# A change to a kernel

A Trainium2 kernel in raw Bass. Each change is traced through the code before it is run; then its result is given, and at the end why.

## The inputs

From the reference program:

~~~python
D_MODEL = 1024
BATCH = 1
SEQ = 512
DEPTH = 2
D_MIX = 1024
M_HEADS = 4
M_HEAD_DIM = 96
M_WIDTH = M_HEADS * M_HEAD_DIM
M_CHUNK = 128
CONV_WIDTH = 4
A_HEADS = 6
A_NOPE = 64
A_ROPE = 32
A_QK_DIM = A_NOPE + A_ROPE
A_V_DIM = 64
A_WIDTH = A_HEADS * A_V_DIM
A_Q_RANK = 256
A_KV_RANK = 128
ROPE_THETA = 10000.0
Q_BLOCK = 128
C_GROUPS = 4
C_GROUP_DIM = 64
C_WIDTH = C_GROUPS * C_GROUP_DIM
C_CHUNK = 128
IN_SIZES = (M_WIDTH, M_WIDTH, M_WIDTH, M_WIDTH, M_HEADS, M_HEADS,
            A_Q_RANK, A_KV_RANK, A_ROPE, C_WIDTH, C_WIDTH)
D_IN = 4 * M_WIDTH + 2 * M_HEADS + A_Q_RANK + A_KV_RANK + A_ROPE + 2 * C_WIDTH
N_GROUPS = 4
EXPERTS_PER_GROUP = 8
N_EXPERTS = N_GROUPS * EXPERTS_PER_GROUP
TOP_K = 2
D_EXPERT = 256
MOE_BLOCK = 256
EPS = 1e-6
N_MEM = 256
HEAD_DIM = 64
ROT_DIM = HEAD_DIM // 4
ROPE_THETA_2 = 500000.0
NEG_INF = -1e30
N_MIXERS = 3
A_HEADS_2 = D_MODEL // HEAD_DIM
A_WIDTH_2 = A_HEADS_2 * HEAD_DIM
A_PATTERNS = ((128, 1), (512, 4), (2048, 16))
def setup_inputs(seed=0):
    out = dict(first_inputs(seed))
    for name, value in second_inputs(seed + 1).items():
        if name != "x":
            out[name + "_2"] = value
    return out
def setup_inputs(seed=0):
    import zlib
    import numpy as np
    out = dict(_drawn_inputs(seed))
    spreads = {}
    factors = {'m_conv_b': 3.65,
     'a_q_norm': 4.406,
     'a_kv_norm': 2.764,
     'a_q_head_norm': 5.742,
     'a_k_head_norm': 4.276,
     'c_v_norm': 8.0,
     'c_b_s': 2.912,
     'ffn_norm': 3.095,
     'b_group': 8.0,
     'b_expert': 5.574,
     'b_lam_q1_2': 64.0,
     'b_lam_k1_2': 64.0,
     'b_lam_q2_2': 200.0,
     'b_lam_k2_2': 8.0,
     'mem_pre_g_2': 3.049,
     'ffn_post_g_2': 3.163,
     'b_sub_g_2': 19.262}
    for name, (base, spread) in spreads.items():
        noise = np.random.default_rng([zlib.crc32(name.encode()), seed]).standard_normal(out[name].shape)
        drawn = base * np.exp(spread * noise) if base else spread * noise
        out[name] = jnp.asarray(drawn.astype(out[name].dtype))
    for name, factor in factors.items():
        out[name] = (out[name] * factor).astype(out[name].dtype)
    return out
~~~

## The kernel

This version passes the check below. Parts that the changes do not touch are left out, as marked.

~~~python
import concourse.bass as bass
from concourse import mybir
from contextlib import ExitStack
P = 128
D = 1024
S = 512
TT = S // P
KC = D // P
LAYERS = 2
BANK = 512
EPS = 1e-6
M_HEADS, M_DIM = 4, 96
M_WIDTH = M_HEADS * M_DIM
M_PAD = M_DIM + 1
CONV = 4
# ... lines 16 to 34 left out
HD = 64
# ... lines 36 to 39 left out
LAM_INIT = 0.8 - 0.6 * 2.718281828459045 ** (-0.3)
# ... lines 41 to 60 left out
def program(nc, a):
    f32, i32 = mybir.dt.float32, mybir.dt.int32
    ACT, ALU, AX = mybir.ActivationFunctionType, mybir.AluOpType, mybir.AxisListType
    ds = bass.ds
    V, A, G, T = nc.vector, nc.scalar, nc.gpsimd, nc.tensor
    ctx = ExitStack()
    with ctx:
        def sb(name, width, dt=f32):
            return ctx.enter_context(nc.sbuf_tensor(name, [P, width], dt))
        def sem(name):
            return ctx.enter_context(nc.semaphore(name))
        x_all = sb("x_res", TT * D)
        RING = 4096
        ring = sb("ring_feat", 2 * RING + KC * S)
# ... lines 75 to 77 left out
        big = sb("big", 12288)
        tmp = sb("tmp", 11264)
        rope = sb("rope", 2 * TT * (A_ROPE // 2 + ROT // 2))
        stat = sb("stat", 256)
# ... lines 82 to 85 left out
        ps = ctx.enter_context(nc.psum_tensor("ps", [P, 8, BANK], f32))
        x = x_all[:, :].rearrange("p (t d) -> p t d", t=TT)
        featv = feat.rearrange("p (c s) -> p c s", c=KC)
# ... lines 89 to 94 left out
        def p2(l, name):
            o, w = PAR2[name]
            return par[l][:, o:o + w]
        def view(buf, at, *shape):
            n = 1
            for s in shape:
                n *= s
            v = buf[:, at:at + n]
            if len(shape) == 1:
                return v
            names = "abcd"[:len(shape)]
            left = " ".join(names)
            return v.rearrange(f"p ({left}) -> p {left}", **{k: s for k, s in zip(names, shape)})
        ident = c_("ident")
# ... lines 109 to 128 left out
        w_loaded = [sem("w_slot0_loaded"), sem("w_slot1_loaded")]
        bank_full = sem("bank_full")
# ... lines 131 to 148 left out
        rotated = sem("rotated")
        x_scores, x_max, x_probs, x_scaled = sem("x_scores"), sem("x_max"), sem("x_probs"), sem("x_scaled")
        x_turned, x_probT, x_out, x_out_read = sem("x_turned"), sem("x_probT"), sem("x_out"), sem("x_out_read")
        count = {}
        def take(engine, what, n=1):
            at = count.get((engine, what), 0)
            count[(engine, what)] = at + n
            return at
        def phase(name, eng):
            n = take(name, "phase") + 1
            eng.drain().then_inc(done[name], 1)
            for other, s in done.items():
                if other != name:
                    eng.wait_ge(s, n)
        def bcast(ap, shape):
            return ap.to_broadcast(shape)
# ... lines 165 to 167 left out
        def open_bank(pe, reader=None, until=None):
            q = take("pe", "bank")
            before = q - ring_state["n"]
            if before >= ring_state["base"]:
                for s, n in freed_by[before]:
                    pe.wait_ge(s, n)
            frees = [] if until is None else [until]
            for e, s in (("act", bank_read_act), ("dve", bank_read_dve)):
                if reader in (e, "both"):
                    total[e] += 1
                    frees.append((s, total[e]))
            freed_by[q] = frees
            reads_of[q] = dict(total)
            where[q] = (q - ring_state["base"]) % ring_state["n"]
            return ps[:, where[q], :]
        def bank_of(q):
            return ps[:, where[q], :]
        def set_ring(pe, n):
            reads_settled("pe", pe)
            ring_state["base"], ring_state["n"] = count.get(("pe", "bank"), 0), n
# ... lines 188 to 208 left out
        def read_bank(name, eng, read, reader=None):
# ... lines 210 to 216 left out
        def reads_settled(name, eng):
            if name == "pe":
                done_reads = total
            else:
                done_reads = reads_of[count[(name, "bank")] - 1]
            if name != "act":
                eng.wait_ge(bank_read_act, done_reads["act"])
            if name != "dve":
                eng.wait_ge(bank_read_dve, done_reads["dve"])
# ... lines 226 to 245 left out
        def turn(name, eng, src, dst, chunks, gain=None, tiles=TT):
            if name == "pe":
                pe_banks(eng, turn_jobs(src, chunks, tiles))
            else:
                read_banks(name, eng, [copier(name, dst[:, c, :], tiles * P,
                                              None if gain is None else gain[:, c:c + 1]) for c in range(chunks)])
            phase(name, eng)
        def ring_slot(n, kc, width):
            return view(ring, (n % 2) * RING, kc, width)
# ... lines 255 to 297 left out
        def entry_norm(name, eng, buf, gain, added=None):
# ... lines 299 to 343 left out
        M = slice(0, M_DIM)
# ... lines 345 to 476 left out
        def up_tile(name, eng, l, t):
            w_uq = p1(l, "w_uq").rearrange("p (k n) -> p k n", k=2)
            w_ukv = p1(l, "w_ukv")
            sq = squares[t % 2]
# ... lines 481 to 559 left out
        def a_scores(name, eng, l, u):
# ... lines 561 to 569 left out
            if name == "dve":
                eng.wait_ge(bank_full, f + 1)
                V.tensor_tensor_reduce(out=a_prob[u % 3][:, 0:width], in0=bank, in1=c_("causal")[:, S - width:S], scale=-1.0,
                                       scalar=3e38, op0=ALU.add, op1=ALU.min,
                                       accum_out=a_nmax[:, u % 3:u % 3 + 1]).then_inc(bank_read_dve, 1)
            if name == "act":
                eng.wait_ge(bank_read_dve, reads_of[q]["dve"])
                A.activation(a_prob[u % 3][:, 0:width], a_prob[u % 3][:, 0:width], ACT.Exp, bias=a_nmax[:, u % 3:u % 3 + 1],
                             scale=-1.0, accum_out=a_rsum[:, h % 2, t:t + 1]).then_inc(a_probs, 1)
# ... lines 579 to 922 left out
        def first_out(name, eng, l, m_norm):
# ... lines 924 to 937 left out
            if name == "pe":
                y_squares.extend([0] * TT)
                banks = [open_bank(eng, until=(half_added, l * TT + t + 1)) for t in range(TT)]
# ... lines 941 to 1001 left out
        R = 8 * D
# ... lines 1003 to 1010 left out
        home, away, rank, far, dest = (view(tmp, R + 1744 + 8 * i, 2 * TT) for i in range(5))
# ... lines 1012 to 1065 left out
        def mem_load(name, eng, l):
# ... lines 1067 to 1071 left out
            if name == "act":
                eng.wait_ge(mem_loaded, 16 * (l + 1))
                for t in range(MT):
                    A.activation(view(tmp, (6 + t) * D, D), mem[:, t, :], ACT.Square, scale=float(D) ** -0.5,
                                 accum_out=mem_ss[:, t:t + 1]).then_inc(mem_squared, 1)
# ... lines 1077 to 1080 left out
        def mem_turn(name, eng, l):
            if name == "pe":
                eng.wait_ge(mem_scaled, MT * (l + 1))
            for b in range(4):
# ... lines 1085 to 1091 left out
                if name == "act":
                    eng.wait_ge(bank_full, f + 1)
                    for i in range(2):
                        k = 2 * b + i
                        m = A.activation(memT[:, k, :], bank[:, i * N_MEM:(i + 1) * N_MEM], ACT.Copy,
                                         scale=p1(l, "memkv_g")[:, k:k + 1])
# ... lines 1098 to 1269 left out
        def router(name, eng, l):
# ... lines 1271 to 1298 left out
            if name == "dve":
                eng.wait_ge(bank_full, f + 1)
                V.tensor_scalar(slots_out, bank, float(EMPTY), None, ALU.add).then_inc(bank_read_dve, 1)
# ... lines 1302 to 1305 left out
            if name == "act":
                eng.wait_ge(gate_logits, l + 1)
                A.activation(e_exp, e_exp, ACT.Exp)
                A.activation(g_exp, g_exp, ACT.Exp).then_inc(gate_exps, 1)
# ... lines 1310 to 1348 left out
        def experts(name, eng, l):
# ... lines 1350 to 1422 left out
            def copy_y(p):
# ... lines 1424 to 1427 left out
                A.activation(e_y[s], ps[:, 6:8, :].rearrange("p b n -> p (b n)"), ACT.Copy).then_inc(y_copied, 1)
# ... lines 1429 to 1469 left out
        def spill_turn(name, eng, l, b):
# ... lines 1471 to 1520 left out
            if name == "act":
# ... lines 1522 to 1524 left out
                A.activation(e_y[0], ps[:, 6:8, :].rearrange("p b n -> p (b n)"), ACT.Copy).then_inc(f["copied"], 1)
# ... lines 1526 to 1572 left out
        qkv = view(big, 0, TT, 3 * D)
# ... lines 1574 to 1584 left out
        UNITS = KC * TT
        def dilated_pe(pe):
            def turn_q(c):
                if c:
                    pe.wait_ge(l_kT_ready, c)
                for t in range(TT):
                    m = T.transpose(ps[:, 7, t * P:(t + 1) * P], qkv[:, t, c * P:(c + 1) * P], ident)
                m.then_inc(l_q_turned, 1)
            def turn_k(c):
                pe.wait_ge(l_qT_ready, c + 1)
                for t in range(TT):
                    m = T.transpose(ps[:, 7, t * P:(t + 1) * P], qkv[:, t, D + c * P:D + (c + 1) * P], ident)
                m.then_inc(l_k_turned, 1)
            def scores(n):
                c, t = divmod(n, TT)
                if t == 0:
                    pe.wait_ge(l_kT_ready, c + 1)
# ... lines 1602 to 1607 left out
                m.then_inc(l_scores, 1)
# ... lines 1609 to 1617 left out
            def output(n):
                c, t = divmod(n, TT)
                pe.wait_ge(l_probT_act, n + 1)
                pe.wait_ge(l_probT_dve, n + 1)
                if t == 0 and c:
                    pe.wait_ge(l_out_read, c)
                for s in range(TT):
                    for j in range(2):
                        at = 2 * D + c * P + j * HD
                        m = T.matmul(ps[j * HD:(j + 1) * HD, 6, t * P:(t + 1) * P], qkv[:, s, at:at + HD],
                                     l_probT[n % 4][:, j, s, :], start=s == 0, stop=s == TT - 1)
                m.then_inc(l_out, 1)
# ... lines 1630 to 1642 left out
        def dilated_dve(dve):
            m = c_("dilated").rearrange("p (t s) -> p t s", t=TT)
            def keys(c):
                dve.wait_ge(l_k_turned, c + 1)
                if c >= 2:
                    dve.wait_ge(l_scores, (c - 1) * TT)
                V.tensor_copy(l_kT[c % 2], ps[:, 7, :]).then_inc(l_kT_ready, 1)
            def masked(n):
                dve.wait_ge(l_scores, n + 1)
                if n >= 4:
                    dve.wait_ge(l_probs_turned, n - 3)
                for j in range(2):
                    op = V.tensor_tensor_reduce(out=l_prob[n % 4][:, j, :], in0=ps[:, (n % 2) * 2 + j, :], in1=m[:, n % TT, :],
                                                scale=-1.0, scalar=3e38, op0=ALU.add, op1=ALU.min,
                                                accum_out=l_nmax[:, n % 4, j:j + 1])
                op.then_inc(l_masked, 1)
            def invert(n):
                dve.wait_ge(l_probs, n + 1)
                V.reciprocal(l_rinv[:, n % 4, :], l_rsum[:, n % 4, :]).then_inc(l_inverted, 1)
            def copy_probs(n):
                dve.wait_ge(l_probs_turned, n + 1)
                if n >= 4:
                    dve.wait_ge(l_out, n - 3)
# ... lines 1666 to 1676 left out
        def dilated_act(act):
            def queries(c):
                act.wait_ge(l_q_turned, c + 1)
                if c >= 2:
                    act.wait_ge(l_scores, (c - 1) * TT)
                A.activation(l_qT[c % 2], ps[:, 7, :], ACT.Copy, scale=float(HD) ** -0.5).then_inc(l_qT_ready, 1)
            def expo(n):
                act.wait_ge(l_masked, n + 1)
                for j in range(2):
                    op = A.activation(l_prob[n % 4][:, j, :], l_prob[n % 4][:, j, :], ACT.Exp, bias=l_nmax[:, n % 4, j:j + 1],
                                      scale=-1.0, accum_out=l_rsum[:, n % 4, j:j + 1])
                op.then_inc(l_probs, 1)
            def copy_probs(n):
                act.wait_ge(l_probs_turned, n + 1)
                if n >= 4:
                    act.wait_ge(l_out, n - 3)
                A.activation(l_probT[n % 4][:, 0], ps[:, 4, :].rearrange("p (s q) -> p s q", s=TT), ACT.Copy).then_inc(l_probT_act, 1)
            def finish(c):
                act.wait_ge(l_out, (c + 1) * TT)
                A.activation(featv[:, c, :], ps[:, 6, :], ACT.Copy).then_inc(l_out_read, 1)
            queries(0)
            for i in range(UNITS + 3):
                if i < UNITS:
# ... lines 1700 to 1702 left out
                if 0 <= i - 2 < UNITS:
                    copy_probs(i - 2)
                if i >= 6 and i % TT == 2:
                    finish(i // TT - 1)
        def dilated_pool(pool):
            for n in range(UNITS):
                pool.wait_ge(l_inverted, n + 1)
                for j in range(2):
                    op = G.tensor_scalar(l_prob[n % 4][:, j, :], l_prob[n % 4][:, j, :], l_rinv[:, n % 4, j:j + 1], 1.0,
                                         ALU.mult, ALU.mult)
                op.then_inc(l_scaled, 1)
        def dilated(name, eng, l):
            if name == "pe":
                reads_settled(name, eng)
                eng.wait_ge(rotated, l + 1)
                dilated_pe(eng)
            if name == "dve":
                eng.wait_ge(par2_loaded[1], 32)
                dilated_dve(eng)
            if name == "act":
                dilated_act(eng)
# ... lines 1724 to 1759 stand in the diff
                    pe.wait_ge(d_probT_ready, n)
                for s in range(TT):
                    m = T.transpose(ps[:, 4, s * P:(s + 1) * P], d_diff[n % 2][:, s * P:(s + 1) * P], ident)
                m.then_inc(d_turned, 1)
            def output(n):
                c, t = divmod(n, TT)
                pe.wait_ge(d_probT_ready, n + 1)
                if n >= 2:
                    pe.wait_ge(d_read, n - 1)
# ... lines 1769 to 1803 stand in the diff
                    dve.wait_ge(d_turned, n - 1)
                V.scalar_tensor_tensor(out=d_diff[n % 2], in0=d_prob[n % 4][:, 0, :], scalar=d_rinv[:, n % 4, 0:1],
# ... lines 1806 to 1831 stand in the diff
                    act.wait_ge(d_mixed, n - 3)
# ... lines 1833 to 1860 stand in the diff
                V.tensor_tensor(lam[:, 0, :], lam[:, 0, :], lam[:, 1, :], ALU.mult)
# ... lines 1862 to 1933 stand in the diff
                w = ring_slot(n, KC, 512)
                if name == "pe":
                    eng.wait_ge(w_loaded[n % 2], 16 * (n // 2 + 1))
                for t in range(TT):
                    if name == "pe":
                        if c == 0:
                            feat_ready(eng, t)
                        def job(bank, t=t, w=w):
                            for k in range(KC):
                                yield T.matmul(bank, featv[:, k, t * P:(t + 1) * P], w[:, k, :], start=k == 0, stop=k == KC - 1)
                        pe_bank(eng, job)
                    if name in ("act", "dve"):
                        read_bank(name, eng, copier(name, qkv[:, t, c * 512:(c + 1) * 512], 512))
                    if c == 0 and t == 0:
                        turn_x(name, eng, TT - 1)
                    if name == "dve" and c == 4:
                        if t == 0:
                            eng.wait_ge(bank_read_act, reads_of[count[("dve", "bank")] - 2]["act"])
                            eng.drain()
                        rotate_tile(eng, t)
# ... lines 1954 to 1959 stand in the diff
            sp.wait_ge(*qkv_free[l])
            for c in range(4):
                dst = m_kT[:, 4 * c:4 * c + 4, :] if c < 2 else m_v[:, :, (c - 2) * 512:(c - 1) * 512]
                sp.dma_start(dst, a["mem_kv"][l, c].rearrange("p (b n) -> p b n", b=4 if c < 2 else 2)).then_inc(kv_in, 16)
# ... lines 1964 to 1977 left out
        def read_y(name, eng, y, t, half, buf, post, q=None):
            cols = slice(half * 512, (half + 1) * 512)
            q = take(name, "bank") if q is None else q
            f = take(name, "full")
            bank = bank_of(q)
            if name == "act":
                eng.wait_ge(bank_full, f + 1)
                A.activation(buf[:, t, cols], bank, ACT.Square, scale=float(D) ** -0.5,
                             accum_out=y_ss(y)[:, half:half + 1]).then_inc(bank_read_act, 1)
# ... lines 1987 to 1992 stand in the diff
            y0, j0 = take(name, "y", TT), take(name, "norm", TT)
            if name == "pe" and not attended:
                eng.wait_ge(x_out_read, X_HEADS * (l + 1))
# ... lines 1996 to 2007 stand in the diff
                        pe_bank(eng, job, "both")
                        if half:
                            y_squares.append(total["act"])
                    elif name != "pool":
                        read_y(name, eng, y0 + t, t, half, buf, gain)
                    if half:
                        add_tile(name, eng, y0 + t, j0 + t, t, buf, nxt)
                        late[name] = (j0, buf, p2(l, nxt))
# ... lines 2016 to 2021 stand in the diff
                for k in range(KC):
                    m = T.matmul(bank[:, tokens], w[:, k, (f % 4) * P:(f % 4 + 1) * P], featv[:, k, tokens], start=k == 0, stop=k == KC - 1)
                return m
            for half in range(2):
                n = take(name, "ring")
                w = ring_slot(n, KC, 512)
                banks = {}
                if name == "pe":
                    eng.wait_ge(w_loaded[n % 2], 16 * (n // 2 + 1))
                    if half == 0:
                        feat_ready(eng, 1)
                for i in range(4):
                    f = 4 * half + i
                    reader = "act" if f % 2 else "dve"
                    if name == "pe":
                        banks[i] = count.get(("pe", "bank"), 0), open_bank(eng, reader)
                        if half == 0:
                            products(banks[i][1], w, f, first)
                        else:
                            products(banks[i][1], w, f, slice(0, S)).then_inc(bank_full, 1)
                            take(name, "full")
                    elif name != "pool":
                        banks[i] = take(name, "bank")
                    if half == 0 and i == 1:
                        turn_x(name, eng, TT - 1)
                if name == "pe" and half == 0:
                    feat_ready(eng, TT - 1)
                    for i in range(4):
                        products(banks[i][1], w, i, second).then_inc(bank_full, 1)
                        take(name, "full")
                elif name in ("act", "dve"):
                    for i in range(4):
                        f = 4 * half + i
                        full = take(name, "full")
                        if name == ("act" if f % 2 else "dve"):
                            eng.wait_ge(bank_full, full + 1)
                            copier(name, m_qT[:, f, :], S, float(X_DIM) ** -0.5)(bank_of(banks[i])).then_inc(
# ... lines 2059 to 2064 left out
        def memory_attention_pe(pe, l):
# ... lines 2066 to 2081 left out
            def output(h):
                pe.wait_ge(x_probT, u0 + (h + 1) * TT)
                if h >= 2:
                    pe.wait_ge(x_out_read, h0 + h - 1)
                for j in range(2):
                    for s in range(MT):
                        m = T.matmul(ps[:, 4 + 2 * (h % 2) + j, :], m_v[:, s, h * X_DIM + j * P:h * X_DIM + (j + 1) * P],
                                     x_probTs[h % 2][:, s, :], start=s == 0, stop=s == MT - 1)
                m.then_inc(x_out, 1)
# ... lines 2091 to 2099 left out
        def memory_attention_dve(dve, l):
            u0 = l * X_UNITS
            def maximum(n):
# ... lines 2103 to 2105 left out
                V.tensor_reduce(x_nmax[:, n % 4:n % 4 + 1], ps[:, n % 2, 0:N_MEM], AX.X, ALU.max, negate=True).then_inc(x_max, 1)
            def scale(n):
# ... lines 2108 to 2116 left out
        def memory_attention_act(act, l):
            u0, h0 = l * X_UNITS, l * X_HEADS
            def expo(n):
# ... lines 2120 to 2122 left out
                A.activation(x_prob[n % 4], ps[:, n % 2, 0:N_MEM], ACT.Exp, bias=x_nmax[:, n % 4:n % 4 + 1],
                             accum_out=x_rsum[:, n % 4:n % 4 + 1]).then_inc(x_probs, 1)
            def copy_probs(n):
# ... lines 2126 to 2129 left out
                A.activation(x_probTs[h % 2][:, :, t * P:(t + 1) * P], ps[:, 2 + n % 2, 0:N_MEM]
                             .rearrange("p (s q) -> p s q", s=MT), ACT.Copy).then_inc(x_probT, 1)
            def finish(h):
                act.wait_ge(x_out, h0 + h + 1)
                A.activation(featv[:, 2 * h:2 * h + 2, :], ps[:, 4 + 2 * (h % 2):6 + 2 * (h % 2), :], ACT.Copy).then_inc(x_out_read, 1)
# ... lines 2135 to 2151 left out
        def gate_up(name, eng, l):
# ... lines 2153 to 2167 left out
            for blk in range(FC // 2):
                n = take(name, "ring")
                w = ring_slot(n, KC, 512)
                if name == "pe":
                    eng.wait_ge(w_loaded[n % 2], 16 * (n // 2 + 1))
                if name == "pe" and blk == 0:
                    first, second, banks = slice(0, 2 * P), slice(2 * P, 4 * P), []
# ... lines 2175 to 2204 left out
        def down_projection(name, eng, l):
# ... lines 2206 to 2209 left out
            banks = {}
# ... lines 2211 to 2218 left out
            for k0, part in DOWN_PARTS:
# ... lines 2220 to 2222 left out
                if name == "pe":
                    eng.wait_ge(w_loaded[n % 2], 16 * (n // 2 + 1))
# ... lines 2225 to 2294 left out
        def run(name, eng):
# ... lines 2296 to 2303 left out
            for l in range(LAYERS):
                if name == "pe":
                    set_ring(eng, 6)
                    mix_start.append((count.get(("pe", "bank"), 0), count.get(("pe", "full"), 0)))
                count[(name, "bank")], count[(name, "full")] = mix_start[l]
# ... lines 2309 to 2320 left out
                if name == "pe":
                    moe_ring.append(count[("pe", "ring")] - 1)
# ... lines 2323 to 2332 left out
            entry_norm(name, eng, entry_buf, p2(0, "mix_g"), arrived)
# ... lines 2334 to 2338 left out
                eng.dma_start(par[1][:, 0:PAR2_W], a["par2"][1]).then_inc(par2_loaded[1], 16)
            for l in range(LAYERS):
                mix_projection(name, eng, l)
                if l == 0:
                    dilated(name, eng, l)
# ... lines 2344 to 2352 stand in the diff
                out_projection(name, eng, l, "mem_post", "ffn_g")
                gate_up(name, eng, l)
                down_projection(name, eng, l)
        l_q_turned, l_qT_ready, l_k_turned, l_kT_ready = sem("l_q_turned"), sem("l_qT_ready"), sem("l_k_turned"), sem("l_kT_ready")
        l_scores, l_masked, l_probs, l_inverted = sem("l_scores"), sem("l_masked"), sem("l_probs"), sem("l_inverted")
# ... lines 2358 to 2367 stand in the diff
            pe.wait_ge(const_loaded, 16)
            run("pe", pe)
        @block.vector
        def _(dve):
# ... lines 2372 to 2384 left out
        def _(sp):
# ... lines 2386 to 2388 left out
            def load(src, kc, width):
# ... lines 2390 to 2392 left out
                sp.dma_start(ring_slot(n, kc, width), src).then_inc(w_loaded[n % 2], 16)
# ... lines 2394 to 2434 left out
            for t in range(TT):
                sp.wait_ge(x_added, count[("dve", "y")] - TT + t + 1)
                sp.dma_start(out_tiles[:, t, :], x[:, t, :]).then_inc(out_stored, 16)
            sp.wait_ge(out_stored, 16 * TT)
def host_layout(inp):
# ... lines 2440 to 2466 left out
    consts = pack(CONSTS, CONST_W, dict(
        ident=np.eye(P), ones=np.ones((P, P)), before=(i < j) * 1.0, upto=(i <= j) * 1.0, later=np.where(i <= j, 0.0, -1e30), causal=causal,
# ... lines 2469 to 2491 left out
    lam = np.concatenate([v[k].reshape(-1) for k in ("b_lam_q1_2", "b_lam_k1_2", "b_lam_q2_2", "b_lam_k2_2")])
    for l in range(LAYERS):
        par2.append(pack(PAR2, PAR2_W, dict(
# ... lines 2495 to 2497 left out
            sub_g=v["b_sub_g_2"].reshape(P, 1), lam=rep(lam))))
# ... lines 2499 to 2523 left out
    for name, shape, dt in (("normed", (S, D), mybir.dt.float32), ("expert_out", (2 * S, D), mybir.dt.float32),
                            ("mem_kv", (LAYERS, 4, P, KC * P), mybir.dt.float32)):
# ... lines 2526 to 2529 left out
~~~

## The check

Each version is built for the chip and then run in the instruction-level simulator with its race detector on. The run must end, and the outputs must be finite and agree with the reference within bounds. A version can fail by a data race, a semaphore race, a deadlock, NaN or inf, wrong values, a read of memory that it has not written, or a refusal by the build. The simulator fills memory that was never written with NaN and refuses most reads of bytes that still belong to an earlier tile.

## Change 1, to the kernel above

~~~diff
--- before.py
+++ after.py
@@ -1724,36 +1724,48 @@
             if name == "pool":
                 dilated_pool(eng)
         neg_lam = stat[:, 200:201]
-        sub_ss = view(stat, 204, TT * KC)
-        UNITS = KC * TT
         d_qT, d_kT = [view(tmp, i * 1024, S) for i in range(2)], [view(tmp, i * 1024 + 512, S) for i in range(2)]
         d_prob = [view(tmp, 2048 + i * 1024, 2, S) for i in range(4)]
         d_diff = [view(tmp, 6144 + i * 512, S) for i in range(2)]
         d_probT = [view(tmp, 7168 + i * 512, TT, P) for i in range(3)]
+        d_junk = [view(tmp, 8704 + i * P, P) for i in range(4)]
         d_nmax, d_rsum, d_rinv = view(stat, 0, 4, 2), view(stat, 8, 4, 2), view(stat, 16, 4, 2)
-        def differential_pe(pe):
+        d_plain, d_small = view(stat, 32, 2, TT), view(stat, 40, 2, TT)
+        d_roots, d_large, d_fits, d_factor = (view(stat, 48 + 16 * i, 2, 2, TT) for i in range(4))
+        Q0, U0 = KC, UNITS
+        def differential_pe(pe, l):
             def turn_q(c):
                 if c:
-                    pe.wait_ge(d_kT_ready, c)
+                    pe.wait_ge(l_kT_ready, Q0 + c)
+                if c >= 4:
+                    pe.wait_ge(d_outT, c - 3)
                 for t in range(TT):
                     m = T.transpose(ps[:, 7, t * P:(t + 1) * P], qkv[:, t, c * P:(c + 1) * P], ident)
-                m.then_inc(d_q_turned, 1)
+                m.then_inc(l_q_turned, 1)
             def turn_k(c):
-                pe.wait_ge(d_qT_ready, c + 1)
+                pe.wait_ge(l_qT_ready, Q0 + c + 1)
                 for t in range(TT):
                     m = T.transpose(ps[:, 7, t * P:(t + 1) * P], qkv[:, t, D + c * P:D + (c + 1) * P], ident)
-                m.then_inc(d_k_turned, 1)
+                m.then_inc(l_k_turned, 1)
+            def turn_out(c):
+                pe.wait_ge(d_out_scaled, c + 1)
+                pe.wait_ge(l_kT_ready, Q0 + min(c + 4, KC))
+                if c:
+                    pe.wait_ge(d_outT, c)
+                for t in range(TT):
+                    m = T.transpose(ps[:, 7, t * P:(t + 1) * P], qkv[:, t, c * P:(c + 1) * P], ident)
+                m.then_inc(d_out_turned, 1)
             def scores(n):
                 c, t = divmod(n, TT)
                 if t == 0:
-                    pe.wait_ge(d_kT_ready, c + 1)
+                    pe.wait_ge(l_kT_ready, Q0 + c + 1)
                 if n >= 2:
-                    pe.wait_ge(d_probs, n - 1)
+                    pe.wait_ge(l_probs, U0 + n - 1)
                 for j in range(2):
                     h = slice(j * HD, (j + 1) * HD)
                     m = T.matmul(ps[:, (n % 2) * 2 + j, :], d_qT[c % 2][h, t * P:(t + 1) * P], d_kT[c % 2][h, :],
                                  start=True, stop=True)
-                m.then_inc(d_scores, 1)
+                m.then_inc(l_scores, 1)
             def turn_diff(n):
                 pe.wait_ge(d_mixed, n + 1)
                 if n:
@@ -1769,35 +1781,51 @@
                 for s in range(TT):
                     m = T.matmul(ps[:, 5 + n % 2, 0:P], d_probT[n % 3][:, s, :], qkv[:, s, 2 * D + c * P:2 * D + (c + 1) * P],
                                  start=s == 0, stop=s == TT - 1)
-                m.then_inc(d_out, 1)
+                m.then_inc(l_out, 1)
             turn_q(0)
             turn_k(0)
-            for i in range(UNITS + 3):
+            for i in range(UNITS + 4):
                 if i < UNITS:
                     scores(i)
-                if 0 <= i - 2 < UNITS:
-                    turn_diff(i - 2)
+                if 0 <= i - 4 < UNITS:
+                    output(i - 4)
                 if i % TT == 1 and i // TT + 1 < KC:
                     turn_q(i // TT + 1)
                 if i % TT == 2 and i // TT + 1 < KC:
                     turn_k(i // TT + 1)
+                if i % TT == 0 and i >= 12:
+                    turn_out(i // TT - 3)
                 if 0 <= i - 3 < UNITS:
-                    output(i - 3)
-        def differential_dve(dve):
+                    turn_diff(i - 3)
+                if i >= UNITS:
+                    if i == UNITS:
+                        pe.wait_ge(l_probs, U0 + UNITS)
+                        out_begin(pe)
+                    out_products(pe, i - UNITS, range(5))
+            for c in range(5, KC):
+                if c > 5:
+                    turn_out(c)
+                pe.wait_ge(d_outT, c + 1)
+                if c < KC - 1:
+                    for t in range(TT):
+                        out_products(pe, t, (c,))
+        def differential_dve(dve, l):
             def keys(c):
-                dve.wait_ge(d_k_turned, c + 1)
+                dve.wait_ge(l_k_turned, Q0 + c + 1)
                 if c >= 2:
-                    dve.wait_ge(d_scores, (c - 1) * TT)
-                V.tensor_copy(d_kT[c % 2], ps[:, 7, :]).then_inc(d_kT_ready, 1)
+                    dve.wait_ge(l_scores, U0 + (c - 1) * TT)
+                V.tensor_copy(d_kT[c % 2], ps[:, 7, :]).then_inc(l_kT_ready, 1)
             def maximum(n):
-                dve.wait_ge(d_scores, n + 1)
+                dve.wait_ge(l_scores, U0 + n + 1)
                 if n >= 4:
-                    dve.wait_ge(d_probs, n - 3)
+                    dve.wait_ge(l_probs, U0 + n - 3)
                 V.tensor_reduce(d_nmax[:, n % 4, :], ps[:, (n % 2) * 2:(n % 2) * 2 + 2, :], AX.X, ALU.max,
                                 negate=True).then_inc(d_max, 1)
             def invert(n):
-                dve.wait_ge(d_probs, n + 1)
-                V.reciprocal(d_rinv[:, n % 4, :], d_rsum[:, n % 4, :]).then_inc(d_inverted, 1)
+                dve.wait_ge(l_probs, U0 + n + 1)
+                if n >= 4:
+                    dve.wait_ge(d_weighed, n - 3)
+                V.reciprocal(d_rinv[:, n % 4, :], d_rsum[:, n % 4, :]).then_inc(l_inverted, 1)
             def mixed(n):
                 dve.wait_ge(d_weighed, n + 1)
                 if n >= 2:
@@ -1806,26 +1834,48 @@
                                        in1=d_prob[n % 4][:, 1, :], op0=ALU.mult, op1=ALU.add).then_inc(d_mixed, 1)
             def finish(n):
                 c, t = divmod(n, TT)
-                dve.wait_ge(d_out, n + 1)
+                dve.wait_ge(l_out, U0 + n + 1)
                 V.tensor_copy(qkv[:, t, c * P:(c + 1) * P], ps[:, 5 + n % 2, 0:P]).then_inc(d_read, 1)
+            def square_sum(n):
+                c, t = divmod(n, TT)
+                o = qkv[:, t, c * P:(c + 1) * P]
+                if t == 0:
+                    if c >= 2:
+                        dve.wait_ge(d_out_scaled, c - 1)
+                    dve.drain()
+                V.tensor_tensor_reduce(out=d_junk[n % 2], in0=o, in1=o, scale=1.0, scalar=0.0, op0=ALU.mult, op1=ALU.add,
+                                       accum_out=d_plain[:, c % 2, t:t + 1])
+            def chunk_sums(c):
+                k = c % 2
+                dve.drain()
+                V.tensor_scalar(d_roots[:, k, 0, :], d_plain[:, k, :], 1e30, 1.0 / P, ALU.min, ALU.mult)
+                dve.wait_ge(d_squared, (c + 1) * TT)
+                V.tensor_scalar(d_large[:, k, 0, :], d_small[:, k, :], 2.0 ** -60, None, ALU.is_ge)
+                V.tensor_scalar(d_fits[:, k, 0, :], d_small[:, k, :], 2.0 ** -4, None, ALU.is_lt)
+                V.tensor_scalar(d_roots[:, k, 1, :], d_small[:, k, :], 2.0 ** -60, 1.0 / P, ALU.max, ALU.mult)
+                dve.drain().then_inc(d_sums, 1)
             keys(0)
-            for i in range(UNITS + 4):
-                if 0 <= i - 2 < UNITS:
-                    mixed(i - 2)
-                if 0 <= i - 1 < UNITS:
-                    invert(i - 1)
+            for i in range(UNITS + 6):
                 if i < UNITS:
                     maximum(i)
                 if i % TT == 2 and i // TT + 1 < KC:
                     keys(i // TT + 1)
-                if 0 <= i - 4 < UNITS:
-                    finish(i - 4)
-        def differential_act(act):
+                if 0 <= i - 1 < UNITS:
+                    invert(i - 1)
+                if 0 <= i - 2 < UNITS:
+                    mixed(i - 2)
+                if 0 <= i - 5 < UNITS:
+                    finish(i - 5)
+                if 0 <= i - 6 < UNITS:
+                    square_sum(i - 6)
+                if i >= 9 and (i - 6) % TT == 3:
+                    chunk_sums((i - 6) // TT)
+        def differential_act(act, l):
             def queries(c):
-                act.wait_ge(d_q_turned, c + 1)
+                act.wait_ge(l_q_turned, Q0 + c + 1)
                 if c >= 2:
-                    act.wait_ge(d_scores, (c - 1) * TT)
-                A.activation(d_qT[c % 2], ps[:, 7, :], ACT.Copy, scale=float(HD) ** -0.5).then_inc(d_qT_ready, 1)
+                    act.wait_ge(l_scores, U0 + (c - 1) * TT)
+                A.activation(d_qT[c % 2], ps[:, 7, :], ACT.Copy, scale=float(HD) ** -0.5).then_inc(l_qT_ready, 1)
             def expo(n):
                 act.wait_ge(d_max, n + 1)
                 if n >= 4:
@@ -1833,28 +1883,76 @@
                 for j in range(2):
                     op = A.activation(d_prob[n % 4][:, j, :], ps[:, (n % 2) * 2 + j, :], ACT.Exp, bias=d_nmax[:, n % 4, j:j + 1],
                                       accum_out=d_rsum[:, n % 4, j:j + 1])
-                op.then_inc(d_probs, 1)
+                op.then_inc(l_probs, 1)
             def copy_diff(n):
                 act.wait_ge(d_turned, n + 1)
                 if n >= 3:
-                    act.wait_ge(d_out, n - 2)
+                    act.wait_ge(l_out, U0 + n - 2)
                 A.activation(d_probT[n % 3], ps[:, 4, :].rearrange("p (s q) -> p s q", s=TT), ACT.Copy).then_inc(d_probT_ready, 1)
+            def square(n):
+                c, t = divmod(n, TT)
+                act.wait_ge(d_read, n + 1)
+                if t == 0 and c >= 2:
+                    act.wait_ge(d_sums, c - 1)
+                if n >= 2:
+                    act.wait_ge(d_squared, n - 1)
+                A.activation(d_junk[2 + n % 2], qkv[:, t, c * P:(c + 1) * P], ACT.Square, scale=2.0 ** -66,
+                             accum_out=d_small[:, c % 2, t:t + 1]).then_inc(d_squared, 1)
+            def copy_out(c):
+                act.wait_ge(d_out_turned, c + 1)
+                A.activation(featv[:, c, :], ps[:, 7, :], ACT.Copy, scale=p2(l, "sub_g")).then_inc(d_outT, 1)
             queries(0)
-            for i in range(UNITS + 2):
+            for i in range(UNITS + 10):
                 if i < UNITS:
                     expo(i)
                 if i % TT == 1 and i // TT + 1 < KC:
                     queries(i // TT + 1)
-                if 0 <= i - 2 < UNITS:
-                    copy_diff(i - 2)
+                if 0 <= i - 3 < UNITS:
+                    copy_diff(i - 3)
+                if 0 <= i - 6 < UNITS:
+                    square(i - 6)
+                if i % TT == 0 and 12 <= i <= UNITS:
+                    copy_out(i // TT - 3)
+            for c in range(KC - 2, KC):
+                copy_out(c)
         def differential_pool(pool):
-            for n in range(UNITS):
-                pool.wait_ge(d_inverted, n + 1)
+            def weigh(n):
+                pool.wait_ge(l_inverted, U0 + n + 1)
                 G.tensor_tensor(out=d_rinv[:, n % 4, 1:2], in0=neg_lam, in1=d_rinv[:, n % 4, 1:2], op=ALU.mult)
                 pool.drain()
                 G.tensor_scalar(d_prob[n % 4][:, 1, :], d_prob[n % 4][:, 1, :], d_rinv[:, n % 4, 1:2], 1.0,
                                 ALU.mult, ALU.mult).then_inc(d_weighed, 1)
-        def differential(name, eng, l):
+            def scale_out(c):
+                k = c % 2
+                plain, far, factor = d_roots[:, k, 0, :], d_roots[:, k, 1, :], d_factor[:, k, 0, :]
+                pool.wait_ge(d_sums, c + 1)
+                G.tensor_scalar(plain, plain, EPS, None, ALU.add)
+                pool.drain()
+                both = d_roots[:, k].rearrange("p a t -> p (a t)")
+                G.tensor_tensor(out=both, in0=both, in1=bcast(stat[:, 255:256], [P, 2 * TT]), op=ALU.pow)
+                pool.drain()
+                G.tensor_scalar(far, far, 2.0 ** -66, None, ALU.mult)
+                pool.drain()
+                G.tensor_tensor(out=far, in0=far, in1=d_fits[:, k, 0, :], op=ALU.mult)
+                pool.drain()
+                G.tensor_tensor(out=far, in0=far, in1=plain, op=ALU.subtract)
+                pool.drain()
+                G.tensor_tensor(out=far, in0=far, in1=d_large[:, k, 0, :], op=ALU.mult)
+                pool.drain()
+                G.tensor_tensor(out=factor, in0=plain, in1=far, op=ALU.add)
+                pool.drain()
+                for t in range(TT):
+                    o = qkv[:, t, c * P:(c + 1) * P]
+                    m = G.tensor_scalar(o, o, d_factor[:, k, 0, t:t + 1], 1.0 - LAM_INIT, ALU.mult, ALU.mult)
+                m.then_inc(d_out_scaled, 1)
+            pool.wait_ge(lam_ready, 1)
+            for n in range(UNITS):
+                weigh(n)
+                if n % TT == 2 and n >= 10:
+                    scale_out((n - 10) // TT)
+            for c in range(KC - 2, KC):
+                scale_out(c)
+        def difference_weight(name, eng):
             lam = p2(1, "lam").rearrange("p (a w) -> p a w", a=4)
             pair = stat[:, 201:203]
             if name == "dve":
@@ -1862,72 +1960,26 @@
                 V.tensor_tensor(lam[:, 2, :], lam[:, 2, :], lam[:, 3, :], ALU.mult)
                 eng.drain()
                 V.tensor_reduce(stat[:, 201:202], lam[:, 0, :], AX.X, ALU.add)
-                V.tensor_reduce(stat[:, 202:203], lam[:, 2, :], AX.X, ALU.add)
-            phase(name, eng)
+                V.tensor_reduce(stat[:, 202:203], lam[:, 2, :], AX.X, ALU.add).then_inc(lam_sums, 1)
             if name == "act":
-                A.activation(pair, pair, ACT.Exp)
-            phase(name, eng)
-            if name == "dve":
+                eng.wait_ge(lam_sums, 1)
+                A.activation(pair, pair, ACT.Exp).then_inc(lam_exps, 1)
+            if name == "dve":
+                eng.wait_ge(lam_exps, 1)
                 V.tensor_tensor(neg_lam, stat[:, 202:203], stat[:, 201:202], ALU.subtract)
                 eng.drain()
-                V.tensor_scalar(neg_lam, neg_lam, -LAM_INIT, None, ALU.add)
-            phase(name, eng)
-            if name == "pe":
-                differential_pe(eng)
-            if name == "dve":
-                differential_dve(eng)
+                V.tensor_scalar(neg_lam, neg_lam, -LAM_INIT, None, ALU.add).then_inc(lam_ready, 1)
+        def differential(name, eng, l):
+            if name == "pe":
+                reads_settled(name, eng)
+                eng.wait_ge(rotated, l + 1)
+                differential_pe(eng, l)
+            if name == "dve":
+                differential_dve(eng, l)
             if name == "act":
-                differential_act(eng)
+                differential_act(eng, l)
             if name == "pool":
                 differential_pool(eng)
-            phase(name, eng)
-            o = qkv[:, :, 0:D]
-            sq = view(tmp, 0, TT, D)
-            small, scaled = stat[:, 64:96], stat[:, 96:128]
-            if name == "dve":
-                V.tensor_scalar(sq, o, 1e15, -1e15, ALU.min, ALU.max)
-                eng.drain()
-                V.tensor_tensor(sq, sq, sq, ALU.mult)
-                eng.drain()
-                V.tensor_reduce(small, sq.rearrange("p t (h w) -> p (t h) w", w=P), AX.X, ALU.add)
-                eng.drain()
-                V.tensor_scalar(sq, o, 2.0 ** -66, None, ALU.mult)
-                eng.drain()
-                V.tensor_tensor(sq, sq, sq, ALU.mult)
-                eng.drain()
-                V.tensor_reduce(scaled, sq.rearrange("p t (h w) -> p (t h) w", w=P), AX.X, ALU.add)
-                eng.drain()
-                V.tensor_scalar(stat[:, 136:168], scaled, 2.0 ** -60, None, ALU.is_ge)
-                V.tensor_scalar(stat[:, 168:200], scaled, 2.0 ** -4, None, ALU.is_lt)
-                eng.drain()
-                V.tensor_scalar(scaled, scaled, 2.0 ** -60, None, ALU.max)
-            phase(name, eng)
-            if name == "pool":
-                half = stat[:, 255:256]
-                G.tensor_scalar(small, small, 1.0 / P, EPS, ALU.mult, ALU.add)
-                G.tensor_scalar(scaled, scaled, 1.0 / P, None, ALU.mult)
-                eng.drain()
-                G.tensor_tensor(out=small, in0=small, in1=bcast(half, [P, 32]), op=ALU.pow)
-                G.tensor_tensor(out=scaled, in0=scaled, in1=bcast(half, [P, 32]), op=ALU.pow)
-            phase(name, eng)
-            if name == "dve":
-                use, fits = stat[:, 136:168], stat[:, 168:200]
-                V.tensor_scalar(scaled, scaled, 2.0 ** -66, None, ALU.mult)
-                eng.drain()
-                V.tensor_tensor(scaled, scaled, fits, ALU.mult)
-                eng.drain()
-                V.tensor_tensor(scaled, scaled, small, ALU.subtract)
-                eng.drain()
-                V.tensor_tensor(scaled, scaled, use, ALU.mult)
-                eng.drain()
-                V.tensor_tensor(small, small, scaled, ALU.add)
-                eng.drain()
-                V.tensor_scalar(small, small, 1.0 - LAM_INIT, None, ALU.mult)
-                eng.drain()
-                for t in range(TT):
-                    v = o[:, t, :].rearrange("p (h w) -> p h w", w=P)
-                    V.tensor_tensor(v, v, small[:, t * KC:(t + 1) * KC].unsqueeze(2).to_broadcast([P, KC, P]), ALU.mult)
-            phase(name, eng)
         def mix_projection(name, eng, l):
             for c in range(6):
                 n = take(name, "ring")
@@ -1954,6 +2006,8 @@
                         if t == TT - 1:
                             eng.drain().then_inc(rotated, 1)
                 slot_done(name)
+                if l == 1 and c == 0:
+                    difference_weight(name, eng)
         m_qT, m_kT, m_v = view(big, 0, KC, S), view(big, 4096, KC, N_MEM), view(big, 6144, MT, D)
         qkv_free = [None, None]
         def load_keys_values(sp, l):
@@ -1987,6 +2041,20 @@
             if name == "dve":
                 eng.wait_ge(bank_read_act, reads_of[q]["act"])
                 V.tensor_tensor(buf[:, t, cols], bank, post[:, cols], ALU.mult).then_inc(bank_read_dve, 1)
+        begun = {}
+        def out_begin(pe):
+            n = take("pe", "ring")
+            set_ring(pe, 8)
+            pe.wait_ge(w_loaded[n % 2], 16 * (n // 2 + 1))
+            begun["w"] = ring_slot(n, KC, 512)
+            begun["banks"] = [open_bank(pe, "both") for t in range(TT)]
+            begun["next"] = [0] * TT
+        def out_products(pe, t, ks):
+            for k in ks:
+                assert k == begun["next"][t]
+                m = T.matmul(begun["banks"][t], featv[:, k, t * P:(t + 1) * P], begun["w"][:, k, :], start=k == 0, stop=k == KC - 1)
+                begun["next"][t] = k + 1
+            return m
         def out_projection(name, eng, l, post, nxt, attended=False):
             buf = view(big, 0 if attended else 8192, TT, D)
             gain = p2(l, post)
@@ -1996,12 +2064,17 @@
             if name == "pe" and attended and l == 0:
                 eng.wait_ge(l_out_read, KC)
             for half in range(2):
-                n = take(name, "ring")
-                w = ring_slot(n, KC, 512)
-                if name == "pe":
-                    eng.wait_ge(w_loaded[n % 2], 16 * (n // 2 + 1))
+                going = bool(begun) and half == 0
+                if name != "pe" or not going:
+                    n = take(name, "ring")
+                    w = ring_slot(n, KC, 512)
+                    if name == "pe":
+                        eng.wait_ge(w_loaded[n % 2], 16 * (n // 2 + 1))
                 for t in range(TT):
-                    if name == "pe":
+                    if name == "pe" and going:
+                        out_products(eng, t, range(begun["next"][t], KC)).then_inc(bank_full, 1)
+                        take(name, "full")
+                    elif name == "pe":
                         def job(bank, t=t, w=w):
                             for k in range(KC):
                                 yield T.matmul(bank, featv[:, k, t * P:(t + 1) * P], w[:, k, :], start=k == 0, stop=k == KC - 1)
@@ -2016,6 +2089,7 @@
                         if t >= 1:
                             turn_x(name, eng, t - 1)
                 slot_done(name)
+                begun.clear()
         def memory_queries(name, eng, l):
             first, second = slice(0, 2 * P), slice(2 * P, 4 * P)
             def products(bank, w, f, tokens):
@@ -2344,9 +2418,7 @@
                     qkv_free[0] = (l_out, UNITS)
                 else:
                     differential(name, eng, l)
-                    turn(name, eng, qkv, featv, KC, bcast(p2(l, "sub_g"), [P, KC]))
-                    if name == "pe":
-                        qkv_free[1] = (bank_full, count[("pe", "full")])
+                    qkv_free[1] = (d_out_turned, KC)
                 out_projection(name, eng, l, "mix_post", "mem_g", attended=True)
                 memory_queries(name, eng, l)
                 memory_attention(name, eng, l)
@@ -2358,10 +2430,11 @@
         l_scaled, l_probs_turned = sem("l_scaled"), sem("l_probs_turned")
         l_probT_act, l_probT_dve = sem("l_probT_act"), sem("l_probT_dve")
         l_out, l_out_read = sem("l_out"), sem("l_out_read")
-        d_q_turned, d_qT_ready, d_k_turned, d_kT_ready = sem("d_q_turned"), sem("d_qT_ready"), sem("d_k_turned"), sem("d_kT_ready")
-        d_scores, d_max, d_probs, d_inverted = sem("d_scores"), sem("d_max"), sem("d_probs"), sem("d_inverted")
+        d_max, d_squared, d_sums, d_out_scaled = sem("d_max"), sem("d_squared"), sem("d_sums"), sem("d_out_scaled")
+        d_out_turned, d_outT = sem("d_out_turned"), sem("d_outT")
+        lam_sums, lam_exps, lam_ready = sem("lam_sums"), sem("lam_exps"), sem("lam_ready")
         d_weighed, d_mixed, d_turned, d_probT_ready = sem("d_weighed"), sem("d_mixed"), sem("d_turned"), sem("d_probT_ready")
-        d_out, d_read = sem("d_out"), sem("d_read")
+        d_read = sem("d_read")
         block = ctx.enter_context(nc.Block())
         @block.tensor
         def _(pe):
~~~

### Trace

1. The diff, hunk by hunk.
- Scratch: `d_junk` at tmp 8704 to 9215; `d_plain`, `d_small` at stat 32 to 47; `d_roots`, `d_large`, `d_fits`, `d_factor` at stat 48 to 111; offsets `Q0` = 8, `U0` = 32.
- PE: `l_` semaphores replace `d_` ones; `output` moves to i-4 and `turn_diff` to i-3; `turn_out` uses bank 7; early `out_products` use banks 0 to 3.
- DVE: reordered loop, `square_sum`, `chunk_sums`.
- ACT: `square`, `copy_out`.
- Pool: `weigh`, `scale_out`, a wait on `lam_ready`.
- `difference_weight` moves into the mix projection (l = 1, c = 0); phases and the old normalisation go.
- `out_begin`, `out_products`, `begun` and the `going` branch appear.
- `qkv_free[1]` becomes `(d_out_turned, KC)`; semaphore declarations change.

2. Do the shared semaphores start at the right counts? The dilated pass leaves turns at 8 and scores, probs, inverted and out at 32. The first new turn waits for 9 at its reader, the first score for 33. Each shared semaphore keeps one incrementing engine: PE for `l_scores` and `l_out`, ACT for `l_probs`, DVE for `l_kT_ready`. `Q0` and `U0` match.

3. Does the pipeline deadlock at the start or in the middle? `turn_diff(0)` is at PE i = 3 and needs `mixed(0)` at DVE i = 2. `copy_diff(0)` is at ACT i = 3 and `output(0)` at PE i = 4. At i = 12, `turn_out(0)` needs `scale_out(0)`, which follows `weigh(10)`. That needs `invert(10)` at DVE i = 11, whose `l_probs` comes from `expo(10)`. `chunk_sums(0)` is at DVE i = 9 and waits for four `d_squared`; `square(3)` is at ACT i = 9, after `copy_diff(6)`, and `turn_diff(6)` is at PE i = 9. Its `mixed(6)` ran at DVE i = 8. Every link goes to work already issued, so no cycle appears.

4. Does the tail hang? At PE i = 32, `turn_out(5)` needs `scale_out(5)` after `weigh(30)`, with `chunk_sums(5)` at DVE i = 29. `copy_out(5)` is at ACT i = 32, inside `12 <= i <= UNITS`. Chunks 6 and 7 are turned after the PE loop and copied after the ACT loop. `out_begin` waits for a weight slot. The SP load order is left out, so the relation of that load to `load_keys_values` cannot be decided.

5. Is bank 7 reused safely? `turn_out(0)` waits for `l_kT_ready` 12, so `keys(3)` has read it. `turn_q(4)` waits for `d_outT` 1. The next `turn_out` waits for the preceding `d_outT`. Each replacement has its reader's wait.

6. Are banks 0 to 3 free for the products? The wait for `l_probs` 64 comes before `out_begin`. Each `expo` waited for `d_max`, so both readers are finished. The second half takes banks 4 to 7 first; `d_outT` 8 covers bank 7 and, through scaling and the sums, the last DVE reads of 5 and 6. `copy_diff(31)` was waited for before `output(31)`. Totals rise in the same t order, once per bank and reader. The products run k = 0..4, then 5, 6, and finally 7 with `stop`. This closes.

7. Can qkv be overwritten early? K reads by the last `turn_k` and V reads by the last output precede `turn_out(7)` on PE. `d_out_turned` 8 comes after it, so the key/value DMA waits for all of them. Pool scaling waits for `d_sums`, after four ACT squares and the DVE sums. This closes too.

8. Who supplies the moved lambda and the gain? DVE took the `par2_loaded[1]` wait in `dilated`; its sums reach ACT through `lam_sums`, and Pool waits for `lam_ready`. ACT reads the `[P, 1]` `sub_g` behind DVE-dependent semaphores. Other owners of stat 200 to 202 during the mix projection, if any, are in omitted lines.

9. How is `finish(n)` ordered before `square_sum(n)`? The first writes `qkv[:, t, ...]` on DVE at i = n+5 and increments `d_read`. The second reads those bytes on DVE at i = n+6. Its `dve.drain()` lies inside `if t == 0`.
For chunk 0: `finish(0)` at i = 5 and `finish(1)` at i = 6 both precede the drain at i = 6. `finish(2)` is at i = 7 and `square_sum(2)` at i = 8; `finish(3)` is at i = 8 and `square_sum(3)` at i = 9. The next drain, in `chunk_sums(0)`, comes after both reads.

10. Does a semaphore close the t = 2 read? At i = 8, before `square_sum(2)`, DVE waits for `l_scores` of unit 8, `l_probs` of 7, `d_weighed` of 6, `d_turned` of 4 and `l_out` of 3. `output(3)` waited for `d_read` 2, only `finish(1)`. `expo(7)` goes back to `maximum(7)`, ahead of `finish(2)` in the queue. `weigh(6)` goes back to `invert(6)` at i = 7, also ahead of `finish(2)`. `turn_diff(4)` is at PE i = 7, after `output(3)`, and reaches no later `finish`. The t = 3 read has the same gap one trip later. A middle chunk repeats it: `finish(18)` at i = 23, `square_sum(18)` at i = 24, drain at i = 22. At the end, `finish(31)` is at i = 36 and `square_sum(31)` at i = 37, with the drain at i = 34.

11. Does queue order alone settle it? The Trainium skill's VectorE page says the automatic pipeline drain does not make a same-engine read-after-write safe, though one intervening DVE operation removed the measured stale read. Several operations intervene here, so stale values are improbable. The race detector asks for an order, however, and only the queue gives one.

12. Does `d_junk` add another pair? In steady state `maximum(X+5)`, `expo(X+5)` and `invert(X+5)` link its two writes. In the tail, `square_sum(28)` at i = 34 and `square_sum(30)` at i = 36 both write `d_junk[0]`. No `invert` remains and no drain lies between. ACT's matching scratch has an explicit wait for `d_squared` n-1; DVE's has none.

13. Can the new square overflow? The old clamp at 1e15 is gone, so an `o` above about 1.8e19 makes `d_plain` infinite before `ALU.min` returns 1e30. The magnitudes cannot be fixed from the printed inputs, so this is secondary.

14. Banks, counts and cross-engine handoffs appear sound. The ranking puts the DVE read of `qkv` after `finish` for t = 2 and 3 first, since it occurs in every chunk with neither drain nor semaphore; the tail `d_junk` writes come next, then possible overflow and the unseen SP order. The forecast is a reported data race, with uncertainty about how strictly same-engine accesses are judged.

Verdict before the run: it fails with a data race (chance of passing: 42 in 100).

### Result

The version failed with a data race.

~~~text
RaceCondition: Single-core race (core 0)
READ(big) without proper synchronization with prior op WRITE(big) which is DVE instruction #1369, but this READ is only synchronized with DVE instructions through #1367.
Prior Instruction I-12138 : DVE TensorCopy wait:S[l_out]>=35 out=[dt.float32@big_set+6144:[[12288, 128], [1, 128]]] in=[dt.float32@ps_set+2560:[[4096, 128], [1, 128]]]  update:S[d_read]++1
Current Instruction I-12151 : DVE TENSOR_TENSOR_REDUCE out=[dt.float32@tmp_set+8704:[[11264, 128], [1, 128]], dt.float32@stat_set+34:[[256, 128], [1, 1]]] in=[dt.float32@big_set+6144:[[12288, 128], [1, 128]], dt.float32@big_set+6144:[[12288, 128], [1, 128]], 0, 1] isa_opcode=174 verify=True op_name=TENSOR_TENSOR_REDUCE rd1_en=True subdim=0 shape=CustomDveShape.TTSS imm2=0.0 row=2 perf_max=0 stateful=False 
~~~

## Trying a fix

Steps 9 and 10 found it: I-12138 is `finish(2)`, `l_out` 35 being `U0` + 3, and I-12151 is `square_sum(2)`, accumulating at `stat` 34. Every unit needs its own drain; one unconditional `dve.drain()` supplies it and also orders step 12's tail `d_junk` writes.

~~~diff
--- before.py
+++ after.py
@@ -1843,5 +1843,5 @@
                     if c >= 2:
                         dve.wait_ge(d_out_scaled, c - 1)
-                    dve.drain()
+                dve.drain()
                 V.tensor_tensor_reduce(out=d_junk[n % 2], in0=o, in1=o, scale=1.0, scalar=0.0, op0=ALU.mult, op1=ALU.add,
                                        accum_out=d_plain[:, c % 2, t:t + 1])
~~~

In every trip `finish(n)` precedes `square_sum(n)`, so a drain at the head of each call completes the copy before its read, for t = 2 and 3 as already for 0 and 1. The drain waits only for earlier DVE work and changes no count or address. The remaining risk is a fault hidden behind this one: the unseen load order in SP, or another owner of `stat` or `tmp`. Chance of passing: 66 in 100.

The patched version produced NaN or inf.

~~~text
NonfiniteError: stat has 512 nonfinite elements, 100%
~~~

### A second try, on top of the first

The first fault is gone: no race is reported, and a nonfinite value that it hid now shows. The message names `stat` and 512 elements, all bad: 128 partitions by `TT` = 4, but no instruction. The likely operand is `d_plain[:, k, :]`, the first four-wide read in `chunk_sums`, so this is step 13's overflow. A value above about 1.8e19 squares past fp32, and smaller ones can overflow in the sum; `ALU.min` with 1e30 comes only after the infinity is stored. The change dropped the old clamp at 1e15. A repair must bound the values before squaring, leaving `qkv` intact: clamp into `d_junk`, drain, and square that. The sum is then at most about 1.28e32. `d_small` scales by 2.0 ** -66 before squaring and needs no clamp.

~~~diff
--- before.py
+++ after.py
@@ -1844,5 +1844,8 @@
                         dve.wait_ge(d_out_scaled, c - 1)
                 dve.drain()
-                V.tensor_tensor_reduce(out=d_junk[n % 2], in0=o, in1=o, scale=1.0, scalar=0.0, op0=ALU.mult, op1=ALU.add,
+                clipped = d_junk[n % 2]
+                V.tensor_scalar(clipped, o, 1e15, -1e15, ALU.min, ALU.max)
+                dve.drain()
+                V.tensor_tensor_reduce(out=clipped, in0=clipped, in1=clipped, scale=1.0, scalar=0.0, op0=ALU.mult, op1=ALU.add,
                                        accum_out=d_plain[:, c % 2, t:t + 1])
             def chunk_sums(c):
~~~

Clamped squares keep `d_plain` finite, and wherever the clamp acts the sum already reaches about 1e30, where `ALU.min` and the `d_large` choice settle the factor as before. The added drain orders the in-place square after the clamp; the drain ahead covers reuse of `d_junk`. The risk left is that the message means another four-wide part of `stat`, or that the unseen SP order still hides a fault. Chance of passing: 77 in 100.

The patched version passed the check.

The pass confirms both patches together; the drain was run alone and met the nonfinite values, the clamp was not run without the drain, and neither version was run on a chip. It is a cure: the copy finishes before the read, and the sum stays finite. "Every unit needs its own drain" is false: t = 0 and 1 were covered, and waiting for `d_read` would do. "Needs no clamp" holds for these inputs and not in general: a row of 128 values near fp32's maximum would overflow `d_small`, as it would have overflowed `scaled` in the old code.

## Why change 1 failed

The race detector's message gives the first rule: a DVE read of bytes that DVE wrote needs a synchronised order, and queue order is not one. Before the change, `phase` put a drain between the last `finish` and the normalisation.

The second run gives the other rule: a clamp or scale that is to keep a sum of squares finite must act before the squaring, because a later `ALU.min` reads an infinity already stored. The old code clamped at 1e15 first. By fp32 arithmetic that `ALU.min` returns 1e30, and where the sum overflows `d_small` is about 2.0 ** -4 or more, so `d_large` sets the plain root aside. The final factor would therefore likely be the same without the clamp, and what the check refuses is the stored infinity; this was not run on a chip.

The VectorE page agrees that the pipeline DRAIN does not make a same-engine read-after-write safe, but measured that one intervening DVE op removes the stale read. Five compute ops intervene in the failing version at t = 2, so likely only the checker objects. This pair on a chip: not run.

The trace in hindsight. The forecast was right. Steps 9 and 10 decided it, naming the t = 2 read and the missing order.

Step 12 does not define X; its link holds with X as the later of the two units, since `square_sum(X-2)` is at i = X+4, `maximum(X+5)` at i = X+5, and `invert(X+5)` at i = X+6 ahead of `square_sum(X)`. Its tail gap between units 28 and 30 stands in the code but was not reported; the patched version has a drain in every `square_sum`.

Step 13 called the overflow secondary and step 14 ranked it below the tail gap. Once the race was cured the check met nonfinite values, and restoring the 1e15 clamp cleared them.

The first result settles step 14's doubt about how strictly the checker judges same-engine accesses. Step 4 left the SP load order open, on omitted lines; the patched version ran to its end, so that order causes no deadlock there.

To carry over. When a DVE read is pipelined behind DVE writes in an unrolled loop, check that a drain, a completion wait or a chain of waits through another engine falls between every write and its read, not only on the trip where `t == 0`. When a rewrite drops a clamp, check that a bound still acts before the square and not after the sum.
